# A change to a kernel

A Trainium2 kernel in Tile. Each change is traced through the code before it is run; then its result is given, and at the end why.

## The inputs

From the reference program:

~~~python
D_MODEL = 1024
BATCH = 1
SEQ = 256
DEPTH = 2
CTX_LEN = 256
GRID_W = 64
CONV_DIM = 512
CONV_K = 31
NA_HEADS = 8
HEAD_DIM = 64
NA_DIM = NA_HEADS * HEAD_DIM
NA_KH_MAX = 8
NA_KW = 16
ROPE_THETA = 10000.0
FFN_DIM = 2816
FFN_CONV_K = 3
N_BRANCH = 2
EPS = 1e-6
GLU_END = 2 * CONV_DIM
QKV_END = GLU_END + 3 * NA_DIM
IN_DIM = QKV_END + N_BRANCH * D_MODEL
kernel_name = "hybrid_conformer_natten_dit_trunk"
_drawn_inputs = setup_inputs
def setup_inputs(seed: int = 0) -> dict:
    key = jax.random.key(seed)
    ks = jax.random.split(key, 24)
    n = jax.random.normal
    f32 = jnp.float32
    D = D_MODEL
    return {
        "x": n(ks[0], (BATCH, SEQ, D), f32),
        "c": n(ks[1], (BATCH, D), f32),
        "ctx": n(ks[2], (BATCH, CTX_LEN, D), f32),
        "c_ctx": n(ks[3], (D,), f32),
        "w_ada": n(ks[4], (DEPTH, D, 6 * D), f32) * (0.5 * D ** -0.5),
        "b_ada": n(ks[5], (DEPTH, 6 * D), f32) * 0.02,
        "norm1_g": 1.0 + 0.02 * n(ks[6], (DEPTH, D), f32),
        "w_in": n(ks[7], (DEPTH, D, IN_DIM), f32) * D ** -0.5,
        "conv_dw": n(ks[8], (DEPTH, CONV_K, CONV_DIM), f32) * CONV_K ** -0.5,
        "conv_dw_b": n(ks[9], (DEPTH, CONV_DIM), f32) * 0.02,
        "conv_ln_g": 1.0 + 0.02 * n(ks[10], (DEPTH, CONV_DIM), f32),
        "conv_ln_b": n(ks[11], (DEPTH, CONV_DIM), f32) * 0.02,
        "w_conv_out": n(ks[12], (DEPTH, CONV_DIM, D), f32) * CONV_DIM ** -0.5,
        "na_rpb": n(ks[13], (DEPTH, NA_HEADS, 2 * NA_KH_MAX - 1, 2 * NA_KW - 1), f32) * 0.1,
        "w_na_out": n(ks[14], (DEPTH, NA_DIM, D), f32) * NA_DIM ** -0.5,
        "w_out": n(ks[15], (DEPTH, D, D), f32) * D ** -0.5,
        "norm2_g": 1.0 + 0.02 * n(ks[16], (DEPTH, D), f32),
        "w_up": n(ks[17], (DEPTH, D, 2 * FFN_DIM), f32) * D ** -0.5,
        "ffn_dw": n(ks[18], (DEPTH, FFN_CONV_K, 2 * FFN_DIM), f32) * FFN_CONV_K ** -0.5,
        "ffn_dw_b": n(ks[19], (DEPTH, 2 * FFN_DIM), f32) * 0.02,
        "w_down": n(ks[20], (DEPTH, FFN_DIM, D), f32) * FFN_DIM ** -0.5,
        "final_norm_g": 1.0 + 0.02 * n(ks[21], (D,), f32),
    }
def setup_inputs(seed=0):
    import zlib
    import numpy as np
    out = dict(_drawn_inputs(seed))
    spreads = {}
    factors = {'norm1_g': 8.0,
     'conv_dw_b': 8.0,
     'conv_ln_g': 8.0,
     'conv_ln_b': 8.0,
     'na_rpb': 8.0,
     'norm2_g': 6.84,
     'ffn_dw_b': 7.105,
     'final_norm_g': 2.748}
    for name, (base, spread) in spreads.items():
        noise = np.random.default_rng([zlib.crc32(name.encode()), seed]).standard_normal(out[name].shape)
        drawn = base * np.exp(spread * noise) if base else spread * noise
        out[name] = jnp.asarray(drawn.astype(out[name].dtype))
    for name, factor in factors.items():
        out[name] = (out[name] * factor).astype(out[name].dtype)
    return out
~~~

## The kernel

This version passes the check below. Parts that the changes do not touch are left out, as marked.

~~~python
from contextlib import ExitStack
import concourse.bass as bass
import concourse.tile as tile
from concourse import mybir
from concourse._compat import with_exitstack
from concourse.masks import make_identity
F32 = mybir.dt.float32
F32R = mybir.dt.float32r
BF16 = mybir.dt.bfloat16
AF = mybir.ActivationFunctionType
ALU = mybir.AluOpType
AX = mybir.AxisListType
P = 128
D = 1024
KD = D // P
DEPTH = 2
S = 256
GW = 64
HEADS = 8
HD = 64
CONV = 512
KC = CONV // P
TAPS = 31
PAD = TAPS // 2
FFN = 2816
KF = FFN // P
EPS = 1e-6
MASKED = -1.0e30
UW = 1024
LAT, CTX = slice(0, S), slice(S, 2 * S)
BADA, N1G, DW, DWB, LNG, LNB, N2G, FDW, FDB, NPAR = 0, 48, 56, 180, 184, 188, 192, 200, 332, 376
U_GLU0, U_V, U_IN, U_NA, U_CO, U_WO, U_UP, U_DN = 0, 2, 6, 36, 40, 44, 52, 96
NU = 118
T_GLU, T_Q, T_K, T_GATE = 0, 6, 10, 14
SWAP16 = [(i + 16) % 32 for i in range(32)]
@with_exitstack
def trunk(ctx: ExitStack, tc: tile.TileContext, xt, cvec, crow, wall, wada, params, bias_t, rope_t, out):
    nc = tc.nc
    pe, act, dve, pool, sp = nc.tensor, nc.scalar, nc.vector, nc.gpsimd, nc.sync
    PS = bass.MemoryType.PSUM
    cp = ctx.enter_context(tc.tile_pool(name="const", bufs=1))
    xp = ctx.enter_context(tc.tile_pool(name="x", bufs=1))
    wp = ctx.enter_context(tc.tile_pool(name="w", bufs=1))
    hp = ctx.enter_context(tc.tile_pool(name="h", bufs=1))
    tp = ctx.enter_context(tc.tile_pool(name="tmp", bufs=1))
    psp = ctx.enter_context(tc.tile_pool(name="ps", bufs=1, space=PS))
    uid = [0]
    def nm(s):
        uid[0] += 1
        return f"{s}_{uid[0]}"
    BANKS = {"main": 4, "sc": 2, "pt": 1, "po": 1}
    def psum(tag="main"):
        return psp.tile([P, 512], F32, tag=tag, bufs=BANKS[tag], name=nm(tag))
    def tmp(w=512):
        return tp.tile([P, w], F32, tag="t", bufs=5, name=nm("t"))
    def small(shape, tag, bufs=2):
        return tp.tile(shape, F32, tag=tag, bufs=bufs, name=nm(tag))
    def sl(w, i):
        return w[:, i * P : (i + 1) * P]
    side = []
    def add_side(gen):
        side.append(gen)
    def slot():
        for g in list(side):
            try:
                next(g)
            except StopIteration:
                side.remove(g)
    def whole(g):
        while True:
            try:
                next(g)
            except StopIteration as e:
                return e.value
    def finish(g):
        for _ in g:
            pass
        if g in side:
            side.remove(g)
    start = ExitStack()
    ea0 = start.enter_context(tc.tile_pool(name="ea0", bufs=1))
    cv = cp.tile([P, KD, 2], F32, name="cv")
    act.dma_start(cv, cvec)
    par = cp.tile([P, DEPTH * NPAR + KD], F32, name="par")
    act.dma_start(par[:, :DW], params[:, :DW])
    ident = cp.tile([P, P], F32, name="ident")
    make_identity(nc, ident)
    one = cp.tile([P, 1], F32, name="one")
    dve.memset(one, 1.0)
    act.activation(small([P, 1], "wb", 4), one, AF.Silu)
    mhalf = cp.tile([P, 4], F32, name="mhalf")
    dve.memset(mhalf, -0.5)
    sil = ea0.tile([P, 2 * KD + 32], F32, name="sil")
    dve.memset(sil, 0.0)
    act.activation(sil[:, : 2 * KD], cv.rearrange("p k s -> p (k s)"), AF.Silu)
    warm = psum("sc")
    def busy(n):
        for _ in range(n):
            mm = pe.matmul(sl(warm, 0), ident, ident, start=True, stop=True)
        return mm
    queue = [busy(14)]
    def queued(f, *a):
        with tc.issue_after(queue[-1].ins):
            queue.append(f(*a))
    def pr(l, off, n):
        return par[:, l * NPAR + off : l * NPAR + off + n]
    lastdma = [None]
    def raw_unit(src, r=None):
        r = wp.tile([P, UW], F32, tag="raw", bufs=4, name=nm("raw")) if r is None else r
        lastdma[0] = sp.dma_start(r, src)
        return r
    def wparts(l, u, at=None, cuts=2):
        r = wp.tile([P, UW], F32, tag="raw", bufs=4, name=nm("raw"))
        hi = (at or wp).tile([P, UW], F32R, tag="whi", bufs=4, name=nm("whi"))
        lo = (at or wp).tile([P, UW], F32R, tag="wlo", bufs=4, name=nm("wlo"))
# ... lines 116 to 118 left out
        def split(c):
            act.copy(hi[:, c], r[:, c])
            dve.tensor_tensor(lo[:, c], r[:, c], hi[:, c].bitcast(F32), ALU.subtract)
        def more():
            for c in cs[1:]:
                split(c)
        split(cs[0])
        return (hi, lo), more
    def wunit(l, u, at=None, cuts=1):
        w, more = wparts(l, u, at, cuts)
        more()
        return w
    def cols(w, i):
        return sl(w[0], i), sl(w[1], i)
    def mm3(ps, w, xh, xl, start, stop):
        pe.matmul(ps, w[0], xh, start=start, stop=False)
        pe.matmul(ps, w[0], xl, start=False, stop=False)
        pe.matmul(ps, w[1], xh, start=False, stop=stop)
    def group(ps, ws, xh, xl, c):
        n = len(ws)
        for k in range(n):
            mm3(ps[:, c], ws[k], xh[k][:, c], xl[k][:, c], k == 0, k == n - 1)
            if k == n // 2 - 1 and c.stop - c.start > S:
                slot()
        slot()
        return ps
    def unit8(l, u, at=None):
        w = wunit(l, u, at)
        return [cols(w, i) for i in range(KD)]
    mods = [cp.tile([P, 6 * KD, 2], F32, name=f"mod{l}") for l in range(DEPTH)]
    def ada_half(ps, u, r):
        for g in range(4):
            mm = pe.matmul(
                ps[32 * g : 32 * g + 32, :S], sil[:, 8 * u + 2 * g : 8 * u + 2 * g + 32], r[:, g * S : (g + 1) * S],
                start=u == 0, stop=u == 1,
            )
        return mm
    def ada_products(l, j, bank, place=lambda: None):
        ps = psum(bank)
        for u in range(2):
            ada_half(ps, u, raw_unit(wada[l, 2 * j + u], place()))
        return ps
    lastev = [None]
    def ada_rows(ps):
        ev = tmp()[:, :S]
        lastev[0] = act.copy(ev, ps[:, :S])
        return ev
    def ada_sums(l, j, ev):
        n = slice(j, j + 9, 8) if l == 0 and j < 8 else slice(2 * j, 2 * j + 2)
        pt = psum("pt")
        for i in range(2):
            mm = pe.transpose(sl(pt, i), sl(ev, i), ident)
        m = mods[l][:, n, :]
        dve.tensor_reduce(m, pt[:, :S].rearrange("p (i g s) -> p i s g", i=2, g=4)[:, :, 0:2, :], AX.X, ALU.add)
        b = par[:, l * NPAR + BADA : l * NPAR + BADA + 6 * KD][:, n].unsqueeze(2).to_broadcast([P, 2, 2])
        dve.tensor_tensor(m, m, b, ALU.add)
        return mm
    def ada_all(chunks, rest=0):
        for l, j in chunks:
            ev = ada_rows(ada_products(l, j, "sc"))
            yield
            yield
            ada_sums(l, j, ev)
            for _ in range(rest):
                yield
    def across(pool_, s, **kw):
        t = pool_.tile([P, D], F32, name=nm("sb"), **kw)
        sp.dma_start(t, crow[s].partition_broadcast(P))
        with tc.issue_after(lastev[0].ins):
            act.activation(t, t, AF.Silu)
        return t
    pace = [1.0]
    def ada_dots(l, tiles, sb, place=lambda: None):
        left = 0
        for n in tiles:
            while left < len(sb):
                yield
                left += pace[0]
            left -= len(sb)
            r = raw_unit(wada[l, n], place())
            for s, v in enumerate(sb):
                dve.tensor_tensor_reduce(
                    tmp().bitcast(BF16), r, v, 1.0, pr(l, BADA + n, 1), ALU.mult, ALU.add, mods[l][:, n, s : s + 1]
                )
    def ada_now(j, place):
        ev = ada_rows(ada_products(0, j, "po", place))
        yield
        ada_sums(0, j, ev)
        gain(0, 1, N1G, j)
    def mod2(l, part, k):
        return mods[l][:, part * KD + k, :]
    def mod(l, part, k, s):
        return mod2(l, part, k)[:, s : s + 1]
    gains = {}
    def gain(l, part, off, k, ns=2):
        if (l, part) not in gains:
            gains[l, part] = cp.tile([P, KD, 2], F32, name=f"gain{l}_{part}")
        a = gains[l, part][:, k, :ns]
        g = pr(l, off + k, 1).to_broadcast([P, ns])
        dve.scalar_tensor_tensor(a, mod2(l, part, k)[:, :ns], 1.0, g, ALU.add, ALU.mult)
    x = [xp.tile([P, 2 * S], F32, name=f"x{k}") for k in range(KD)]
    class SumSq:
        def __init__(self, T, at, apart):
            self.T, self.n, self.apart = T, 0, apart
            self.acc = at
            self.parts = [self.acc]
        def add(self, src, last=False):
            T = self.T
            if self.n == 0:
                act.activation(self.acc[:, :T], src, AF.Square)
            elif last and T == S and self.apart:
                q = tmp()[:, :T]
                dve.tensor_tensor(q, src, src, ALU.mult)
                self.parts.append(q)
            else:
                q = tmp()[:, :T]
                act.activation(q, src, AF.Square)
                if last and self.apart:
                    self.parts.append(q)
                else:
                    dve.tensor_tensor(self.acc[:, :T], self.acc[:, :T], q, ALU.add)
            self.n += 1
    def sum_squares(n, T, apart=False):
        at = tp.tile([P, 512], F32, tag="ss", name=nm("ss"))
        return [SumSq(T, at[:, i * T : (i + 1) * T], apart) for i in range(n)]
    def rstd(ss, n, bank):
        nt = ss.T // P
        pt = psum("pt")
        for i, p in enumerate(ss.parts):
            for t in range(nt):
                pe.matmul(
                    pt[:, t : t + 1], sl(p, t), one, start=i == 0 and t == 0, stop=i == len(ss.parts) - 1,
                    skip_group_check=True,
                )
        return (yield from root(pt, nt, n, bank))
    def root(pt, nt, n, bank):
        red = small([P, nt], "red")
        mid = dve.tensor_scalar(red, pt[:, :nt], 1.0 / n, EPS, ALU.mult, ALU.add)
        rs = small([P, nt], "rs")
        pool.tensor_tensor(rs, red, mhalf[:, :nt], ALU.pow)
        yield mid
        yield
        pb = psum(bank)
        for t in range(nt):
            pe.transpose(sl(pb, t), rs[:, t : t + 1].to_broadcast([P, P]), ident)
        return pb
    def h_tiles():
        return [[hp.tile([P, 2 * S + 2], F32R, tag=f"h{i}{k}", name=nm("h")) for k in range(KD)] for i in range(2)]
    def modulated(l, pb, scale, shift, k, h, streams):
        hi, lo = h[0][k], h[1][k]
        y = tmp()
        for s in streams:
            c = slice(s * S, (s + 1) * S)
            o = (s - streams[0]) * S
            a, b = gains[l, scale][:, k, s : s + 1], mod(l, shift, k, s)
            dve.scalar_tensor_tensor(y[:, c], x[k][:, c], a, pb[:, o : o + S], ALU.mult, ALU.mult)
            high = act.activation(hi[:, c], y[:, c], AF.Identity, bias=b)
            low = dve.scalar_tensor_tensor(lo[:, c], y[:, c], b, hi[:, c].bitcast(F32), ALU.add, ALU.subtract)
        return high, low
    def norm(l, acc, scale, shift, goff, h, streams, rest=0):
        for _ in range(rest):
            yield
        pb = yield from rstd(acc, D, "po")
        for k in range(KD):
            if streams[0] == 0:
                gain(l, scale, goff, k, 1 if l == DEPTH - 1 and scale == 4 else 2)
        for k in range(KD):
            modulated(l, pb, scale, shift, k, h, streams)
            if k % 2:
                yield
    HALF = [slice(0, HD), slice(HD, P)]
    class Attention:
        def __init__(self, l, eb, T, V, oh, ol):
            self.l, self.eb, self.T, self.V, self.oh, self.ol = l, eb, T, V, oh, ol
            self.todo, self.soft, self.pv, self.n, self.at = [], [], [], 0, 0
            self.ctx, self.pairs, self.last = [], 0, None
        def pair(self, j, q, k, bt, last):
            self.pairs, self.last = self.pairs + 1, last
            self.todo.append((self.n, LAT, [(j, qt, q, k, bt) for qt in range(2)]))
            if self.T > S:
                self.ctx.append((j, None, q, k, None))
                if len(self.ctx) == 2:
                    self.todo.append((self.n, CTX, self.ctx))
                    self.ctx = []
        def busy(self):
            return self.todo or self.soft or self.pv
        def ahead(self, j):
            while any(it[0] <= j for _, _, its in self.todo for it in its):
                self.step(True)
        def run(self):
            while True:
                self.step()
                yield
        def step(self, now=False):
            self.n += 1
            since = self.n - self.at
            if not now and (since < (4 if self.todo else 3 if self.soft else 2) or not self.todo and self.pairs < 4):
                return
            if self.todo and not now and self.n - self.todo[0][0] < 2:
                return
            self.at = self.n
            pv, self.pv = self.pv, []
            soft, self.soft = self.soft, []
            for what, its, pps in soft:
                with tc.issue_after(self.last.ins), tc.issue_after(self.done.ins):
                    self.turn(what, its, pps)
            for work in pv:
                self.values(*work, "sc" if work[0] == CTX and not (soft or self.todo) else "po")
            if self.todo:
                _, what, its = self.todo.pop(0)
                outs = [self.products(it, [psum(t) for t in tags]) for it, tags in zip(its, (("sc", "sc"), ("pt", "main")))]
                self.soft.append((what, its, [(self.scores if what == LAT else self.ctx_scores)(it, o) for it, o in zip(its, outs)]))
        def product(self, out, q, k, c, d):
            for n, (a, b) in enumerate(((0, 0), (0, 1), (1, 0))):
                for o, r in zip(out, HALF):
                    pe.matmul(o, q[r, a, c], k[r, b, d], start=n == 0, stop=n == 2)
        def products(self, it, out):
            j, qt, q, k, bt = it
            if qt is not None:
                self.product(out, q, k, slice(qt * P, (qt + 1) * P), slice(0, 2 * S))
            else:
                for t in range(2):
                    self.product([ps[:, t * S : (t + 1) * S] for ps in out], q, k, slice(S + t * P, S + (t + 1) * P), CTX)
            return out
        def scores(self, it, out):
            qt, bt = it[1], it[-1]
            pps = []
            for i, ps in enumerate(out):
                mx = small([P, 1], "mx")
                p2, b2 = ps.rearrange("p (a k) -> p a k", a=2), bt[:, 2 * qt + i :: 4 - 2 * qt - i, :]
                dve.tensor_tensor_reduce(p2, p2, b2, -1.0, 3.0e38, ALU.add, ALU.min, mx)
                pp = self.eb.tile([P, 512], F32, tag="pp", bufs=4, name=nm("pp"))
                sm = small([P, 1], "sm")
                self.exp = act.activation(pp, ps, AF.Exp, bias=mx, scale=-1.0, accum_out=sm)
                ri = small([P, 1], "ri")
                dve.reciprocal(ri, sm)
                self.done = act.mul(pp, pp, ri)
                pps.append(pp)
            return pps
        def ctx_scores(self, it, out):
            pps = []
            for ps in out:
                mx = small([P, 2], "mx2")
                dve.tensor_reduce(mx, ps.rearrange("p (q k) -> p q k", q=2), AX.X, ALU.max, negate=True)
                pp = self.eb.tile([P, 512], F32, tag="pp", bufs=4, name=nm("pp"))
                sm = small([P, 2], "sm2")
                for t in range(2):
                    c = slice(t * S, (t + 1) * S)
                    self.exp = act.activation(pp[:, c], ps[:, c], AF.Exp, bias=mx[:, t : t + 1], accum_out=sm[:, t : t + 1])
                ri = small([P, 2], "ri2")
                dve.reciprocal(ri, sm)
                for t in range(2):
                    c = slice(t * S, (t + 1) * S)
                    self.done = act.mul(pp[:, c], pp[:, c], ri[:, t : t + 1])
                pps.append(pp)
            return pps
        def turn(self, what, its, pps):
            pts = [self.eb.tile([P, 4, S], F32, tag="pT", bufs=4, name=nm("pT")) for _ in range(2)]
            for n, tags in enumerate((("sc", "sc"), ("pt", "main"))):
                for i, pp in enumerate(pps[n]):
                    pt = psum(tags[i])
                    if what == LAT:
                        for kt in range(4):
                            pe.transpose(sl(pt, kt), sl(pp, kt), ident)
                        act.copy(pts[i][:, :, n * P : (n + 1) * P], pt.rearrange("p (k q) -> p k q", k=4))
                    else:
                        for t in range(2):
                            for kt in range(2):
                                pe.transpose(pt[:, kt * S + t * P : kt * S + (t + 1) * P], sl(pp, 2 * t + kt), ident)
                        act.copy(pts[i][:, 2 * n : 2 * n + 2, :], pt.rearrange("p (k q) -> p k q", k=2))
            js = [its[0][0]] if what == LAT else [it[0] for it in its]
            self.pv.append((what, js, pts))
        def values(self, what, js, pts, bank):
            po = psum(bank)
            kts = range(4) if what == LAT else range(2, 4)
            for n, j in enumerate(js):
                c = slice(n * S, (n + 1) * S)
                for kt in kts:
                    for i in range(2):
                        h = 2 * j + i
                        pe.matmul(
                            po[i * HD : (i + 1) * HD, c], self.V[kt][:, h * HD : (h + 1) * HD],
                            pts[i][:, 2 * n + kt - kts[0], :], start=kt == kts[0], stop=kt == kts[-1],
                        )
            for n, j in enumerate(js):
                c = slice(n * S, (n + 1) * S)
                act.copy(self.oh[j][:, what], po[:, c])
                dve.tensor_tensor(self.ol[j][:, what], po[:, c], self.oh[j][:, what].bitcast(F32), ALU.subtract)
    sums0 = psum("pt")
    def sum0(q, first, last):
        for t in range(4):
            mm = pe.matmul(sums0[:, t : t + 1], sl(q, t), one, start=first and t == 0, stop=last, skip_group_check=True)
        return mm
    ada0 = psum("po")
    for k in range(KD):
        sp.dma_start(x[k], xt[k])
        q = tmp()
        if k < KD - 1:
            act.activation(q, x[k], AF.Square)
        else:
            act.activation(q[:, LAT], x[k][:, LAT], AF.Square)
            dve.tensor_tensor(q[:, CTX], x[k][:, CTX], x[k][:, CTX], ALU.mult)
        if k >= KD - 2:
            queued(sum0, q, False, k == KD - 1)
        elif k % 2:
            dve.tensor_tensor(q, q, prev, ALU.add)
            queued(sum0, q, k == 1, False)
            queued(busy, 3)
        prev = q
        if k >= KD - 3 and k != KD - 2:
            ra = raw_unit(wada[0, k // (KD - 1)])
            if k < KD - 1:
                queued(ada_half, ada0, 0, ra)
    queued(ada_half, ada0, 1, ra)
    h1 = h_tiles()
    for l in range(DEPTH):
        last = l == DEPTH - 1
        NS = 1 if last else 2
        T = NS * S
        ALL = slice(0, T)
        with ExitStack() if last else start as e1a:
            ea = e1a.enter_context(tc.tile_pool(name=f"ea{l}", bufs=1)) if last else ea0
            cb = [ea.tile([P, NS, S], F32, name=f"cb{l}_{j}") for j in range(KC)]
            oh = [ea.tile([P, T], F32R, name=f"oh{l}_{j}") for j in range(4)]
            ol = [ea.tile([P, T], F32R, name=f"ol{l}_{j}") for j in range(4)]
            rope = ea.tile([P, 2, S], F32, name=f"rope{l}")
            NU_ = KC if last else 2
            us = [ea.tile([P, NS, S + 2 * PAD], F32, name=f"u{l}_{i}") for i in range(NU_)]
# ... lines 447 to 449 left out
            def new_gate(pool_, n):
                g = pool_.tile([P, T], F32, name=f"g{l}_{n}")
                gates.append(g)
                return g
            taps = []
            def conv_tap(j, t):
                w = par[:, l * NPAR + DW + j * TAPS + t : l * NPAR + DW + j * TAPS + t + 1]
                src = us[j % NU_][:, :, t : t + S]
                if t == 0:
                    dve.tensor_scalar(cb[j], src, w, pr(l, DWB + j, 1), ALU.mult, ALU.add)
                else:
                    dve.scalar_tensor_tensor(cb[j], src, w, cb[j], ALU.mult, ALU.add)
            rate = [0]
            def conv_run():
                while True:
                    for _ in range(rate[0]):
                        if taps:
                            conv_tap(*taps.pop(0))
                    yield
            def glu(j, pa, pg):
                while taps and taps[0][0] <= j - NU_:
                    conv_tap(*taps.pop(0))
                sg = tmp()
                act.activation(sg[:, :T], pg[:, :T], AF.Sigmoid)
                dve.tensor_tensor(
                    us[j % NU_][:, :, PAD : PAD + S],
                    pa[:, :T].rearrange("p (s t) -> p s t", s=NS),
                    sg[:, :T].rearrange("p (s t) -> p s t", s=NS), ALU.mult,
                )
                taps.extend((j, t) for t in range(TAPS))
            def in_group(t, c, tag="main"):
                return group(psum(tag), unit8(l, U_IN + t), *h1, c)
            def glu_groups(j):
                pa = in_group(T_GLU + 2 * (j - 1), ALL)
                pg = in_group(T_GLU + 2 * (j - 1) + 1, ALL)
                glu(j, pa, pg)
            raw_gates = []
            def gate(pool_, n, raw=True):
                ps = in_group(T_GATE + n, ALL)
                g = new_gate(pool_, n)
                if raw:
                    act.copy(g, ps[:, :T])
                    raw_gates.append(g)
                else:
                    act.activation(g, ps[:, :T], AF.Sigmoid)
            with ExitStack() as e1b:
                eb = e1b.enter_context(tc.tile_pool(name=f"eb{l}", bufs=1))
                V = [eb.tile([P, CONV], F32, name=f"V{l}_{t}") for t in range(4)]
                att = Attention(l, eb, T, V, oh, ol)
                def v_tile(pv, w, k, toks, parts=range(3)):
                    i = k % 2
                    for t in toks:
                        c = slice(t * P, (t + 1) * P)
                        b = slice(i * 512, (i + 1) * 512)
                        for n in parts:
                            pe.matmul(
                                pv[t], h1[n == 1][k][:, c], w[n == 2][:, b], start=k + n == 0, stop=k == KD - 1 and n == 2
                            )
                if l == 0:
                    pv = [psum() for _ in range(4)]
                    places = [0]
                    def place():
                        places[0] += 1
                        if places[0] % 2:
                            return eb.tile([P, UW], F32, tag="q", bufs=2, name=nm("raw"))
                        return eb.tile([P, UW], F32, tag="k", bufs=2, name=nm("raw"))
                    sums = root(sums0, 4, D, "po")
                    next(sums)
                    ev = ada_rows(ada0)
                    rv = wp.tile([P, UW], F32, tag="raw", bufs=4, name=nm("raw"))
                    wv = [wp.tile([P, UW], F32R, tag=t, bufs=4, name=nm(t)) for t in ("whi", "wlo")]
# ... lines 521 to 524 left out
                    wg = [wp.tile([P, UW], F32R, tag=t, bufs=4, name=nm(t)) for t in ("whi", "wlo")]
                    with tc.issue_after(lastev[0].ins):
                        act.copy(wv[0][:, cuts[0]], rv[:, cuts[0]])
                    def low_part(w, r, c):
                        dve.tensor_tensor(w[1][:, c], r[:, c], w[0][:, c].bitcast(F32), ALU.subtract)
                    def more():
                        act.copy(wg[0][:, cuts[0]], rg[:, cuts[0]])
                        act.copy(pb, ps)
                        act.copy(wv[0][:, cuts[1]], rv[:, cuts[1]])
                        act.copy(wg[0][:, cuts[1]], rg[:, cuts[1]])
                        for w, r, c in ((wv, rv, cuts[0]), (wg, rg, cuts[0]), (wv, rv, cuts[1])):
                            low_part(w, r, c)
# ... lines 537 to 539 left out
                    with tc.issue_after(queue[-1].ins):
                        ps = whole(sums)
                        queue.append(busy(6))
                    pb = tp.tile([P, 512], F32, tag="ss", name="rstd0")
                    pg0 = [psum("sc") for _ in range(2)]
                    wgs = {0: wg}
                    parts0 = [(k, i) for k in range(KD) for i in range(2)]
                    def glu0(n):
                        for _ in range(n):
                            k, i = parts0.pop(0)
                            if k == 4 and i == 0:
                                with tc.issue_after(low[0].ins), tc.issue_after(low[1].ins):
                                    wgs[1] = wunit(l, U_GLU0 + 1)
                            wg = wgs[k // 4]
                            mm3(pg0[i], cols(wg, 4 * i + k % 4), h1[0][k][:, ALL], h1[1][k][:, ALL], k == 0, k == KD - 1)
                    for k in range(KD):
                        if k % 2 == 0 and k:
                            with tc.issue_after(low[0].ins), tc.issue_after(low[1].ins):
                                wv = wunit(l, U_V + k // 2, cuts=2)
                        low = modulated(0, ps if k == 0 else pb, 1, 0, k, h1, (0, 1))
                        if k == 0:
                            with tc.issue_after(low[0].ins), tc.issue_after(low[1].ins):
                                more()
                            with tc.issue_after(queue[-1].ins):
                                v_tile(pv, wv, k, range(4), parts=(0,))
                            v_tile(pv, wv, k, range(4), parts=(1,))
                        elif k == 1:
                            with tc.issue_after(low[1].ins):
# ... lines 568 to 572 left out
                        if k + 1 < KD:
                            nxt = ada_now(k + 1, place)
                            next(nxt)
                        v_tile(pv, wv, k, range(4), parts=range(3) if k else (2,))
                        if k + 1 < KD:
                            finish(nxt)
# ... lines 579 to 581 left out
                else:
                    sp.dma_start(rope, rope_t)
                    pg0 = [psum("sc") for _ in range(2)]
                    for uu in range(2):
                        wg = wunit(l, U_GLU0 + uu)
# ... lines 587 to 596 left out
                def qk(j):
                    att.ahead(j - 2)
                    bt = eb.tile([P, 5, S], F32, tag="bias", bufs=2 if last else 1, name=nm("bias"))
                    both = []
                    for what in range(2):
                        w = T if what == 0 else 2 * S
                        sc = HD ** -0.5 if what == 0 else 1.0
                        ps = in_group((T_Q, T_K)[what] + j, slice(0, w))
                        if what == 0:
                            with tc.issue_after(lastdma[0].ins):
                                sp.dma_start(bt, bias_t[l, j])
                        r1, r2 = tmp(), tmp()
                        dve.tensor_tensor(r1[:, LAT], ps[:, LAT], rope[:, 0, :], ALU.mult)
                        dve.stream_shuffle(r2[:, LAT], ps[:, LAT], SWAP16)
                        dve.tensor_tensor(r2[:, LAT], r2[:, LAT], rope[:, 1, :], ALU.mult)
                        dve.tensor_tensor(r1[:, LAT], r1[:, LAT], r2[:, LAT], ALU.add)
                        f = eb.tile([P, 2, w], F32R, tag="qk"[what], bufs=2, name=nm("qk"))
                        for src, c in ((r1, LAT), (ps, CTX))[: w // S]:
                            act.activation(f[:, 0, c], src[:, c], AF.Identity, scale=sc)
                            end = dve.scalar_tensor_tensor(
                                f[:, 1, c], src[:, c], sc, f[:, 0, c].bitcast(F32), ALU.mult, ALU.subtract
                            )
                        both.append(f)
                    att.pair(j, *both, bt, end)
                if l == 0:
                    for t in range(4):
                        act.copy(V[t], pv[t])
                    qk(0)
                    arun = att.run()
# ... lines 626 to 629 left out
                else:
                    wvs = [wunit(l, U_V + uu) for uu in range(4)]
                    for half in range(2):
                        pv = {t: psum() for t in (2 * half, 2 * half + 1)}
                        for k in range(KD):
                            v_tile(pv, wvs[k // 2], k, pv)
                            if k % 2:
                                slot()
                        for t, p in pv.items():
                            act.copy(V[t], p)
                    glu_groups(2)
                    rate[0] = 3
# ... lines 642 to 645 left out
                if last:
                    add_side(arun)
                    for j in range(1, 4):
                        gate(ea, n)
                        n += 1
                        qk(j)
                while att.busy() and n < (14 if last else 5):
                    gate(ea, n)
                    n += 1
# ... lines 655 to 660 left out
            with ExitStack() as e1c:
                ec = e1c.enter_context(tc.tile_pool(name=f"ec{l}", bufs=1))
                if l == 0:
                    sb0 = [across(ec, s) for s in range(2)]
                    def ada_more():
                        yield from ada_all([(0, 8)])
                        yield from ada_dots(0, range(26, 40), sb0)
# ... lines 668 to 670 left out
                sh_ = [ec.tile([P, T], F32R, name=f"sh{l}_{j}") for j in range(KC)]
                sl_ = [ec.tile([P, T], F32R, name=f"sl{l}_{j}") for j in range(KC)]
                def layer_norm():
# ... lines 674 to 680 left out
                    sm = tp.tile([P, 512], F32, tag="ss", name=nm("ss"))
# ... lines 682 to 684 left out
                    yield
                    pm = psum("po")
                    pe.matmul(pm[:, :T], one.to_broadcast([P, P]), sm[:, :T], start=True, stop=True)
                    (s2,) = sum_squares(1, T)
                    for j in range(KC):
# ... lines 690 to 692 left out
                    yield
                    pb = yield from rstd(s2, CONV, "po")
                    for j in range(KC):
                        sg = tmp()
# ... lines 697 to 699 left out
                        dve.scalar_tensor_tensor(flat[j], flat[j], b, sg[:, :T], ALU.add, ALU.mult)
                        act.copy(sh_[j], flat[j])
                        dve.tensor_tensor(sl_[j], flat[j], sh_[j].bitcast(F32), ALU.subtract)
                        yield
# ... lines 704 to 709 left out
                z = h_tiles()
                if not last:
                    g2 = ada_all([(0, j) for j in range(9, 13)], 4)
                    add_side(g2)
                def branch(base, xh, xl):
                    for n in range(0, KD, 2):
                        w = wunit(l, base + n // 2)
                        for i in range(2):
                            yield n + i, group(psum(), [cols(w, 4 * i + k) for k in range(KC)], xh, xl, ALL)
                for n, pa in branch(U_NA, oh, ol):
                    dve.tensor_tensor(gates[KD + n], pa[:, :T], gates[KD + n], ALU.mult)
                finish(ln)
                pace[0] = 0.0
                for n, pc in branch(U_CO, sh_, sl_):
                    t = tmp()[:, :T]
                    dve.tensor_tensor(t, pc[:, :T], gates[n], ALU.mult)
                    dve.tensor_tensor(t, t, gates[KD + n], ALU.add)
                    act.copy(z[0][n][:, :T], t)
                    dve.tensor_tensor(z[1][n][:, :T], t, z[0][n][:, :T].bitcast(F32), ALU.subtract)
                def residual(ss_, ps, part, n, s, off):
                    c = slice(s * S, (s + 1) * S)
                    dve.scalar_tensor_tensor(x[n][:, c], ps[:, off : off + S], mod(l, part, n, s), x[n][:, c], ALU.mult, ALU.add)
                    ss_.add(x[n][:, c], n == KD - 1)
                h2 = z
                RAW = slice(S, 2 * S + 2)
                def plain(k):
                    hi, lo = z[0][k][:, CTX], z[1][k][:, CTX]
                    g = gains[l, 4][:, k, 0:1]
                    lastev[0] = act.activation(hi, x[k][:, LAT], AF.Identity, scale=g)
                    dve.scalar_tensor_tensor(lo, x[k][:, LAT], g, hi.bitcast(F32), ALU.mult, ALU.subtract)
                def plain_shift(k):
                    hi, lo = (z[i][k][:, 2 * S : 2 * S + 2] for i in range(2))
                    b = mod(l, 3, k, 0).to_broadcast([P, 2])
                    act.copy(hi, b)
                    dve.tensor_tensor(lo, b, hi.bitcast(F32), ALU.subtract)
                if not last:
                    finish(g2)
                sss = sum_squares(NS, S)
# ... lines 748 to 751 left out
                NB = KD if last else KD // 2
                for n in range(NB):
                    ps = group(psum(), unit8(l, U_WO + n), *z, ALL)
                    for s in range(NS):
                        residual(sss[s], ps, 2, n, s, s * S)
# ... lines 757 to 762 left out
                for s in range(NS if held else 0):
                    for n, w in zip(range(NB, KD), held):
                        c = slice(s * S, (s + 1) * S)
                        ps = psum()
                        for k in range(KD):
                            mm3(ps[:, c], w[k], z[0][k][:, c], z[1][k][:, c], k == 0, k == KD - 1)
# ... lines 769 to 775 left out
        with ExitStack() as e2:
            ef = e2.enter_context(tc.tile_pool(name=f"ef{l}", bufs=1))
            if not last:
                finish(nl)
                nl = norm(l, sss[1], 4, 3, N2G, h2, (1,))
                add_side(nl)
            else:
                sums = rstd(sss[0], D, "po")
            def ffn_conv(ps, t):
                c = tmp()[:, :T].rearrange("p (s t) -> p s t", s=NS)
                pv_ = ps[:, :T].rearrange("p (s t) -> p s t", s=NS)
                w = [pr(l, FDW + 3 * t + i, 1) for i in range(3)]
                act.activation(c, pv_, AF.Identity, bias=pr(l, FDB + t, 1), scale=w[1])
                dve.scalar_tensor_tensor(
                    c[:, :, 1:], pv_[:, :, : S - 1], w[0], c[:, :, 1:], ALU.mult, ALU.add
                )
                dve.scalar_tensor_tensor(
                    c[:, :, : S - 1], pv_[:, :, 1:], w[2], c[:, :, : S - 1], ALU.mult, ALU.add
                )
                return c
            fh, fl = {}, {}
            def ffn_out(i, pa, pg):
# ... lines 798 to 801 left out
                dve.tensor_tensor(ca_, ca_, cg_, ALU.mult)
                if not last and i == KF - 1:
                    while not both:
                        next(ad)
                if i < KF - 1 or last:
                    a = ef.tile([P, T], F32R, name=f"fh{l}_{i}")
                    b = ef.tile([P, T], F32R, name=f"fl{l}_{i}")
                else:
                    ab = ef.tile([P, 2 * T], F32R, tag="late", name=f"fhl{l}_{i}")
                    a, b = ab[:, :T], ab[:, T:]
                lastev[0] = act.copy(a, ca_)
                dve.tensor_tensor(b, ca_, a.bitcast(F32), ALU.subtract)
                fh[i], fl[i] = a, b
            ups = [U_UP + t for i in range(KF) for t in (i, KF + i)]
            first = [unit8(l, u, ef if last else None) for u in ups[:4]]
            pss = [psum("sc"), psum("sc"), psum(), psum()]
            if last:
                with tc.issue_after(lastev[0].ins):
                    act.activation(small([P, 1], "mx"), one, AF.Silu)
                for k in range(KD):
                    for w, ps in zip(first, pss):
                        mm3(ps[:, : S + 2], w[k], h2[0][k][:, RAW], h2[1][k][:, RAW], k == 0, k == KD - 1)
                    if k == 2:
# ... lines 825 to 829 left out
                rb = ef.tile([P, 512], F32, name="rstd1")
                act.copy(rb[:, LAT], pb[:, LAT])
                for i, ps in enumerate(pss):
                    b = small([P, 1], "wb", 4)
                    act.copy(b, ps[:, S : S + 1])
                    u = ef.tile([P, S], F32, name=f"u{l}_{i}")
                    dve.tensor_tensor(u, ps[:, LAT], rb[:, LAT], ALU.mult)
                    act.activation(u, u, AF.Identity, bias=b)
                    pss[i] = u
            else:
                for k in range(KD):
                    for w, ps in zip(first, pss):
                        mm3(ps[:, LAT], w[k], h2[0][k][:, LAT], h2[1][k][:, LAT], k == 0, k == KD - 1)
                    slot()
                finish(nl)
            for i in range(2):
                if not last:
                    for k in range(KD):
                        for w, ps in zip(first[2 * i : 2 * i + 2], pss[2 * i : 2 * i + 2]):
                            mm3(ps[:, CTX], w[k], h2[0][k][:, CTX], h2[1][k][:, CTX], k == 0, k == KD - 1)
                if not last:
                    ffn_out(i, pss[2 * i], pss[2 * i + 1])
            if not last:
                sb = [across(ef, 0), across(ef, 1, tag="late")]
                both = []
                def ada_later():
                    yield from ada_dots(0, range(40, 48), sb)
                    yield from ada_dots(1, range(0, 16), sb)
                    both.append(True)
                    yield from ada_dots(1, range(16, 40), sb[:1])
                ad = ada_later()
                add_side(ad)
                pace[0] = 0.7
            for i in range(2, KF):
                w = [unit8(l, ups[2 * i + t]) for t in range(2)]
                pa, pg = (group(psum(), w_, *h2, ALL) for w_ in w)
                ffn_out(i, pa, pg)
                if last and i in (3, 4):
                    ffn_out(i - 3, pss[2 * i - 6], pss[2 * i - 5])
            if not last:
                h1 = h_tiles()
            if last:
# ... lines 872 to 874 left out
            NB = 0 if last else KD - 2
            if not last:
                pace[0] = 0.55
            else:
                pace[0] = 0.3
                row = lambda: ef.tile([P, UW], F32, tag="row", bufs=2, name=nm("row"))
                add_side(ada_dots(1, range(40, 48), [across(ef, 0)], row))
            for streams, ns in [((0, 1), range(NB)), *(((s,), range(NB, KD)) for s in range(NS))]:
                wu = None
                c = slice(streams[0] * S, (streams[-1] + 1) * S)
                for n in ns:
                    ps = psum()
                    for k in range(KF):
                        t = n * KF + k
                        if t % 8 == 0 or not wu:
                            wu = wunit(l, U_DN + t // 8)
                        mm3(ps[:, c], cols(wu, t % 8), fh[k][:, c], fl[k][:, c], k == 0, k == KF - 1)
# ... lines 892 to 895 left out
                    if last:
                        scaled = act.mul(x[n][:, CTX], x[n][:, LAT], par[:, DEPTH * NPAR + n : DEPTH * NPAR + n + 1])
                        if n == KD - 2:
                            with tc.issue_after(scaled.ins):
                                act.activation(small([P, 1], "wb", 4), one, AF.Sqrt)
                if not last and streams == (0,):
                    finish(ad)
                if not last and len(streams) == 1:
                    nl = norm(1, sss[streams[0]], 1, 0, N1G, h1, streams, streams[0])
                    add_side(nl)
            if last:
                std, rs = small([P, 2], "red"), small([P, 2], "rs")
                pt = psum("pt")
                for i, p in enumerate(sss[0].parts):
                    for t in range(2):
                        pe.matmul(
                            pt[:, t : t + 1], sl(p, t), one, start=i == 0 and t == 0, stop=i == len(sss[0].parts) - 1,
                            skip_group_check=True,
                        )
                act.activation(std, pt[:, 0:2], AF.Sqrt, bias=eps, scale=1.0 / D)
                dve.reciprocal(rs, std)
                pb = psum("po")
                for t in range(2):
                    pe.transpose(sl(pb, t), rs[:, t : t + 1].to_broadcast([P, P]), ident)
                for k in range(0, KD, 2):
                    y = tmp()
                    for i in range(2):
                        c = slice(i * S, (i + 1) * S)
                        dve.tensor_tensor(y[:, c], x[k + i][:, CTX], pb[:, LAT], ALU.mult)
                        if k == 0:
                            sp.dma_start(out[0][:, c], y[:, c])
                    if k:
                        sp.dma_start(out[k // 2], y)
def _tiles(w):
    import numpy as np
    k, n = w.shape
    return np.ascontiguousarray(w.reshape(k // P, P, n // P, P).transpose(2, 1, 0, 3)).reshape(n // P, P, k)
def _units(w_in, w_conv_out, w_na_out, w_out, w_up, w_down):
    import numpy as np
    t_in = _tiles(w_in)
    glu0 = [np.concatenate([t_in[0][:, h], t_in[4][:, h]], axis=1) for h in (slice(0, 512), slice(512, 1024))]
    v = w_in[:, 2048:2560].reshape(4, 2, P, 512).transpose(0, 2, 1, 3).reshape(4, P, UW)
    glu = [t_in[i] for j in range(1, 4) for i in (j, 4 + j)]
    branch = [np.concatenate(list(_tiles(w)[i : i + 2]), axis=1) for w in (w_na_out, w_conv_out) for i in range(0, 8, 2)]
    down = _tiles(w_down).reshape(8, P, KF, P).transpose(0, 2, 1, 3).reshape(22, 8, P, P)
    down = down.transpose(0, 2, 1, 3).reshape(22, P, UW)
    return np.stack([*glu0, *v, *glu, *t_in[8:16], *t_in[20:36], *branch, *_tiles(w_out), *_tiles(w_up), *down])
def _ada_units(w):
    import numpy as np
    u = np.ascontiguousarray(w.transpose(0, 2, 1)).reshape(DEPTH, 48, P, UW).copy()
    u[0, :16] = w[0][:, : 2 * D].reshape(2, 4, P, 2, 8, P).transpose(4, 0, 2, 1, 3, 5).reshape(16, P, UW)
    u[0, 16:26] = w[0].reshape(2, 4, P, 24, S).transpose(3, 0, 2, 1, 4)[8:13].reshape(10, P, UW)
    return u
def _rope_tables():
    import numpy as np
    half = HD // 2
    inv = (np.float32(10000.0) ** (-np.arange(0, half, 2, dtype=np.float32) / np.float32(half))).astype(np.float32)
    t = np.arange(S)
    pos = np.stack([(t // GW), (t % GW)]).astype(np.float32)
    d = np.arange(P) % HD
    ang = pos[d // half] * inv[d % 16][:, None]
    cos, sin = np.cos(ang.astype(np.float64)), np.sin(ang.astype(np.float64))
    sin = np.where((d % half < 16)[:, None], -sin, sin)
    return np.stack([cos, sin], axis=1).astype(np.float32)
# ... lines 960 to 965 left out
    at = np.where(inside, kc[None] - c[:, None] + 15, 0)
# ... lines 967 to 972 left out
def kernel(**inputs):
# ... lines 974 to 978 left out
    def chan(v):
        return v.reshape(-1, P).T
# ... lines 981 to 1005 left out
    args = [
        nc.dram_tensor(f"in_{n}", v.shape, mybir.dt.from_np(v.dtype), kind="ExternalInput").ap()
        for n, v in arrays.items()
    ]
    out = nc.dram_tensor("out_0", (KD // 2, P, 2 * S), F32, kind="ExternalOutput").ap()
# ... lines 1011 to 1016 left out
~~~

## The check

Each version is built for the chip and then run in the instruction-level simulator with its race detector on. The run must end, and the outputs must be finite and agree with the reference within bounds. A version can fail by a data race, a semaphore race, a deadlock, NaN or inf, wrong values, a read of memory that it has not written, or a refusal by the build. The simulator fills memory that was never written with NaN and refuses most reads of bytes that still belong to an earlier tile. Tile gives a tile its slot at its first write; tiles of one tag take their slots in the order in which the code first writes them, while other ready work may be reordered; a deadlock over slots is found when the kernel is built.

## Change 1, to the kernel above

~~~diff
--- before.py
+++ after.py
@@ -319,14 +319,14 @@
             self.at = self.n
             pv, self.pv = self.pv, []
             soft, self.soft = self.soft, []
+            for work in pv:
+                self.values(*work, "sc" if work[0] == CTX and not (soft or self.todo) else "po")
             for what, its, pps in soft:
                 with tc.issue_after(self.last.ins), tc.issue_after(self.done.ins):
                     self.turn(what, its, pps)
-            for work in pv:
-                self.values(*work, "sc" if work[0] == CTX and not (soft or self.todo) else "po")
             if self.todo:
                 _, what, its = self.todo.pop(0)
-                outs = [self.products(it, [psum(t) for t in tags]) for it, tags in zip(its, (("sc", "sc"), ("pt", "main")))]
+                outs = [self.products(it, [psum(t) for t in tags]) for it, tags in zip(its, (("main", "main"), ("sc", "sc")))]
                 self.soft.append((what, its, [(self.scores if what == LAT else self.ctx_scores)(it, o) for it, o in zip(its, outs)]))
         def product(self, out, q, k, c, d):
             for n, (a, b) in enumerate(((0, 0), (0, 1), (1, 0))):
@@ -375,17 +375,17 @@
         def turn(self, what, its, pps):
             pts = [self.eb.tile([P, 4, S], F32, tag="pT", bufs=4, name=nm("pT")) for _ in range(2)]
             for n, tags in enumerate((("sc", "sc"), ("pt", "main"))):
-                for i, pp in enumerate(pps[n]):
-                    pt = psum(tags[i])
+                outs = [psum(t) for t in tags]
+                for src in range(4):
+                    o = src * P if what == LAT else src % 2 * S + src // 2 * P
+                    for halves in (HALF, HALF[::-1]):
+                        for pt, pp, r in zip(outs, pps[n], halves):
+                            pe.transpose(pt[:, o + r.start : o + r.stop], sl(pp, src)[r], ident[r, r])
+                for pt, pT in zip(outs, pts):
                     if what == LAT:
-                        for kt in range(4):
-                            pe.transpose(sl(pt, kt), sl(pp, kt), ident)
-                        act.copy(pts[i][:, :, n * P : (n + 1) * P], pt.rearrange("p (k q) -> p k q", k=4))
+                        act.copy(pT[:, :, n * P : (n + 1) * P], pt.rearrange("p (k q) -> p k q", k=4))
                     else:
-                        for t in range(2):
-                            for kt in range(2):
-                                pe.transpose(pt[:, kt * S + t * P : kt * S + (t + 1) * P], sl(pp, 2 * t + kt), ident)
-                        act.copy(pts[i][:, 2 * n : 2 * n + 2, :], pt.rearrange("p (k q) -> p k q", k=2))
+                        act.copy(pT[:, 2 * n : 2 * n + 2, :], pt.rearrange("p (k q) -> p k q", k=2))
             js = [its[0][0]] if what == LAT else [it[0] for it in its]
             self.pv.append((what, js, pts))
         def values(self, what, js, pts, bank):
~~~

### Trace

1. The hunks, in order.
 - Hunk 1a, `step`: the `values` loop moves ahead of the `turn` loop. It touches tags "po"/"sc", the `pT` slots, `oh` and `ol`.
 - Hunk 1b: product banks go from ("sc","sc"),("pt","main") to ("main","main"),("sc","sc").
 - Hunk 2, `turn`: both banks of a pair are taken first. Each 128x128 transpose becomes two transposes with `sl(pp, src)[r]` and `ident[r, r]`, interleaved over the two banks. The evacuation copies follow.

2. Hunk 1a: can `values` read something not yet made?
 - `pv, self.pv = self.pv, []` takes the work that an earlier `turn` appended, so its `pts` were filled by copies traced in an earlier step.
 - `pT` has 4 slots. `values` reads the old two, and `turn` then writes two new ones. At most 4 are live, and the old pair is now read earlier.
 - The condition `not (soft or self.todo)` sees the same local `soft` and the same `self.todo`, since `pop(0)` comes later.
 - On the last CTX work the bank is "sc", with no turn or products in that step. On the others it is "po", and `act.copy` plus the `tensor_tensor` into `ol` release it.
 - The moved block carries no wait of its own; `issue_after` encloses only `turn`. Nothing fails here.

3. Hunk 1b: does "main" with 4 slots jam?
 - The heaviest caller is `glu_groups`. `pa` is held until `glu`, and `pg` is half written when `slot()` at `k == n // 2 - 1` runs a step.
 - Inside that step the main tiles are, in first-write order, M (`turn`, n=1), X1 and X2. With `pa` and `pg` that is five names on four slots.
 - M is released by its `act.copy`, whose inputs are transposes already ahead in PE order and whose held edge (`done`) belongs to earlier work.
 - Slots come from a free pool, so X2 takes M's slot instead of waiting for `pa`. The remaining live set is `pa`, `pg`, X1, X2.
 - X1 and X2 are then read by `scores` or `ctx_scores` in the same step, by instructions that do not need `pg`.
 - `qk` holds only one open group at its mid slot, since the first projection has been consumed in trace order. A `gate` holds one.
 - `ahead` runs `step(True)` before `in_group` opens a tile, so repeated forced steps meet no open main tile.
 - No cycle appears in the printed lines.

4. Does "sc" or "pt" jam?
 - `turn` n=0 takes both "sc" tiles and its two copies release them. Products of item 1 then take them again.
 - "pt" is now used only by `turn` in attention.
 - In-order PE meets only releases whose producers precede it. This closes on `act.copy(pT[...])`.

5. Hunk 2 operands.
 - For r = 0:64, `sl(pp, src)[r]` is [64,128], `ident[r, r]` is [64,64] and the output is [128,64] in fp32. For r = 64:128 both inputs start at partition 64, a legal row position, and the identity block on the diagonal is again an identity.
 - `ident` is written once by `make_identity`. `pp` is fully written by `act.mul` in LAT and by both `t` halves in CTX.

6. Hunk 2 indices.
 - LAT: src=0 gives o=0, src=1 gives 128, src=3 gives 384. The columns o+0:64 and o+64:128 tile the bank.
 - CTX: src=0 gives 0, src=1 gives 256, src=2 gives 128, src=3 gives 384. The old form with src = 2t+kt was kt*256+t*128, which is the same.
 - All 512 columns are written before the copy, so nothing unwritten is read. A transpose into the bank may clear written-bits, but nothing accumulates there. The values are right if the writes land.

7. Which row tiles write each bank? The stream for n=0, src=0, with banks b0 and b1:
 - T1: b0 columns 0:64, rows 0-63.
 - T2: b1 columns 64:128, rows 64-127.
 - T3: b0 columns 64:128, rows 64-127.
 - T4: b1 columns 0:64, rows 0-63.
 - src=1 then starts with T5: b0, rows 0-63, and T6: b1, rows 64-127. src=3 ends in the same way.
 - So b0 receives T1 from row tile 0 and T3 from row tile 64, and b1 receives T2 from 64 and T4 from 0.

8. What orders T1 against T3? They are on one engine, so there is only queue order.
 - The Trainium skill's page "PSUM — Partial Sum Buffer" says different row tiles cannot access one bank at the same time, that the ISA does not stop it and software must, and that such writes raise the collision error or give wrong sums.
 - Tile's bank tracking leaves two TensorE instructions to queue order, which is not enough across row tiles. One PSUM tile per row tile would make it safe.
 - In the old `turn` every transpose used all 128 rows. In `product`, `zip(out, HALF)` binds each bank to one half. The new loop breaks that separation through `HALF[::-1]`.

9. Does the interleave close the gap?
 - T3 shares rows 64-127 with T2, so it follows T2's streaming. The skill's page "TensorE: Matmul & The Clock Gate" says matmuls start and end in program order, so T1 ends no later than T2. That suggests T1 has left b0 before T3 writes.
 - T5 after T4 (rows 0-63) gives the same argument against T3, and T6 starts after T5.
 - This is a timing argument resting on equal sizes. No semaphore or shared row group joins T1 to T3 directly. Whether the detector accepts in-order completion as an ordering is not stated by the skill. The hazard is therefore likely but not certain to be reported.

10. Evacuation: `act.copy` of b0 depends on all writes to b0. Later PE work is in b1 or the next pair's banks, which differ until release. No cross-engine bank overlap appears.

11. Left-out lines (`wparts`, `layer_norm`, `ffn_out`, `_bias_layout`, `kernel`) are not touched by the diff, and nothing is inferred from them.

12. Weighing. Slots, indices, operand shapes and the reordering hold up. The single serious place is `pe.transpose(pt[:, o + r.start : o + r.stop], sl(pp, src)[r], ident[r, r])`, which sends two row tiles into one PSUM bank with queue order alone. The forecast is a reported bank conflict at the first `turn`. The alternative is a pass, if the alternation is counted as serializing the writes.

Verdict before the run: it fails with a data race (chance of passing: 40 in 100).

### Result

The version failed with a data race.

~~~text
PsumBankConflict: PSUM bank conflict (core 0): PE WRITE(sc_169_1016) and the earlier PE WRITE(sc_169_1016) both use PSUM bank 0, partitions 0-31, and nothing orders them: the earlier instruction is PE instruction #460 and engine PE is only synchronized with PE instructions through #387. PSUM collision: two Tensor Engine matmuls from different row tiles (stationary operands at SBUF partitions 0 and 64, tiling mode 64x128) write the same PSUM bank quadrant (partitions 0-127 and 0-127) without ordering. The PE array runs different row tiles of one tiling mode concurrently; on trn2 this is NRT error 1004 (PSUM_COLLISION) at 4 or more fp32 columns per matmul and silently wrong sums at 1-2 columns.
Prior Instruction I-1018 :  PE Matmult wait:S[Activation_49]>=69 out=[dt.float32@sc_169_1016_set:[[512, 128], [1, 64]]] in=[dt.float32@ident_80_set:[[128, 64], [1, 64]], dt.float32@pp_132_852_set:[[512, 64], [1, 128]]] start_tensor_calc=True stop_tensor_calc=True is_transpose=True tile_size=(64, 128) tile_position=(0, 0) 
Current Instruction I-1020 :  PE Matmult out=[dt.float32@sc_169_1016_set+64:[[512, 128], [1, 64]]] in=[dt.float32@ident_80_set+8256:[[128, 64], [1, 64]], dt.float32@pp_132_852_set+32768:[[512, 64], [1, 128]]] start_tensor_calc=True stop_tensor_calc=True is_transpose=True tile_size=(64, 128) tile_position=(64, 0) 
~~~

## Why change 1 failed

Another version passed the same check. Against the failing version:

~~~diff
--- before.py
+++ after.py
@@ -373,22 +373,23 @@
                 pps.append(pp)
             return pps
         def turn(self, what, its, pps):
-            pts = [self.eb.tile([P, 4, S], F32, tag="pT", bufs=4, name=nm("pT")) for _ in range(2)]
+            pT = self.eb.tile([P, 2, 4, S], F32, tag="pT", bufs=2, name=nm("pT"))
             for n, tags in enumerate((("sc", "sc"), ("pt", "main"))):
-                outs = [psum(t) for t in tags]
-                for src in range(4):
-                    o = src * P if what == LAT else src % 2 * S + src // 2 * P
-                    for halves in (HALF, HALF[::-1]):
-                        for pt, pp, r in zip(outs, pps[n], halves):
-                            pe.transpose(pt[:, o + r.start : o + r.stop], sl(pp, src)[r], ident[r, r])
-                for pt, pT in zip(outs, pts):
+                outs = [psum(t).rearrange("p (i s q) -> p i s q", i=2, s=4) for t in tags]
+                for i, pp in enumerate(pps[n]):
+                    for s in range(4):
+                        src = s if what == LAT else s % 2 * 2 + s // 2
+                        for pt, r in zip(outs, HALF):
+                            pe.transpose(pt[:, i, s], sl(pp, src)[r], ident[r, r])
+                for pt, r in zip(outs, HALF):
                     if what == LAT:
-                        act.copy(pT[:, :, n * P : (n + 1) * P], pt.rearrange("p (k q) -> p k q", k=4))
+                        act.copy(pT[:, :, :, n * P + r.start : n * P + r.stop], pt)
                     else:
-                        act.copy(pT[:, 2 * n : 2 * n + 2, :], pt.rearrange("p (k q) -> p k q", k=2))
+                        to = pT[:, :, 2 * n : 2 * n + 2].rearrange("p i k (t q) -> p i (k t) q", t=2)
+                        act.copy(to[:, :, :, r], pt)
             js = [its[0][0]] if what == LAT else [it[0] for it in its]
-            self.pv.append((what, js, pts))
-        def values(self, what, js, pts, bank):
+            self.pv.append((what, js, pT))
+        def values(self, what, js, pT, bank):
             po = psum(bank)
             kts = range(4) if what == LAT else range(2, 4)
             for n, j in enumerate(js):
@@ -398,7 +399,7 @@
                         h = 2 * j + i
                         pe.matmul(
                             po[i * HD : (i + 1) * HD, c], self.V[kt][:, h * HD : (h + 1) * HD],
-                            pts[i][:, 2 * n + kt - kts[0], :], start=kt == kts[0], stop=kt == kts[-1],
+                            pT[:, i, 2 * n + kt - kts[0]], start=kt == kts[0], stop=kt == kts[-1],
                         )
             for n, j in enumerate(js):
                 c = slice(n * S, (n + 1) * S)
~~~

In `turn`, `for halves in (HALF, HALF[::-1])` with `zip(outs, pps[n], halves)` makes one bank receive `sl(pp, src)[r]` first from partitions 0-63 and then from 64-127. The message names that pair for the first "sc" bank: I-1018 at tile position (0, 0) writes columns 0-63, and I-1020 at (64, 0) writes columns 64-127 of `sc_169_1016`. The transpose between them goes to the other bank.

The deciding rule is on the skill's PSUM page and in the message: different row tiles of one tiling mode may not write one bank quadrant without an order. Tile leaves two PE instructions to queue order, so PE is synchronized with itself only through #387, while the earlier write is #460. Disjoint columns do not help.

The repair's `zip(outs, HALF)` with `pt[:, i, s]` gives each bank one half only. Its copies put the q halves back together in `pT`. That cures the hazard rather than silencing the check. The original kernel was protected by transposes over all 128 rows.

On a chip the message gives error 1004 at four or more columns, and each write here has 64. The skill page reports the same for two row tiles. Whether the transpose in between spaces this exact pair far enough apart was not run, and software must not rely on it.

The trace in hindsight. The forecast was right, by the real cause. Steps 7 and 8 decided it: T1 and T3 put rows 0-63 and then 64-127 into b0, and they are I-1018 and I-1020 of the message. Step 9 left open whether in-order completion counts as ordering; the result settles that the checker does not accept it, and leaves the chip's timing for this spacing open. Steps 3 and 4, on slots, rested partly on the free-pool behaviour; the build produced a program, so no slot deadlock was found. No second fault was named.

To carry over. When full-height transposes or matmuls are split into partition halves to run as row tiles, list for each PSUM bank which row tile writes it. Two row tiles of one tiling mode in one bank quadrant need more than PE queue order, even with disjoint columns.
